# A change to a kernel

A Trainium2 kernel in raw Bass for eight cores. Each change is traced through the code before it is run; then its result is given, and at the end why.

## The inputs

From the reference program:

~~~python
D_MODEL = 2048
BATCH = 8
SEQ = 2048
DEPTH = 1
CHUNK = 64
SUB_CHUNK = 16
N_SUB = CHUNK // SUB_CHUNK
A_HEADS = 8
A_HEAD_DIM = 128
A_WIDTH = A_HEADS * A_HEAD_DIM
B_HEADS = 4
B_KEY_DIM = 128
B_VAL_DIM = 256
B_KEY_WIDTH = B_HEADS * B_KEY_DIM
B_VAL_WIDTH = B_HEADS * B_VAL_DIM
GK_RANK = 16
GATE_LOGIT_NORMALIZER = 16.0
IN_WIDTH = 4 * A_WIDTH + 2 * B_KEY_WIDTH + 2 * B_VAL_WIDTH + GK_RANK + 2 * D_MODEL
FFN_HIDDEN = -(-(8 * D_MODEL) // (3 * 256)) * 256
N_MOD = 6
EPS = 1e-6
kernel_name = "hgrn2_gla_parallel_hybrid_adaln"
def setup_inputs(seed: int = 0) -> dict:
    key = jax.random.key(seed)
    ks = jax.random.split(key, 20)
    D, L = D_MODEL, DEPTH
    def nrm(k, shape, s):
        return jax.random.normal(k, shape, jnp.float32) * s
    return {
        "x": nrm(ks[0], (BATCH, SEQ, D), 1.0),
        "c": nrm(ks[1], (BATCH, D), 1.0),
        "w_ada": nrm(ks[2], (L, D, N_MOD * D), 0.5 * D ** -0.5),
        "b_ada": nrm(ks[3], (L, N_MOD * D), 0.01),
        "norm1_w": 1.0 + nrm(ks[4], (L, D), 0.02),
        "w_in": nrm(ks[5], (L, D, IN_WIDTH), D ** -0.5),
        "w_gk2": nrm(ks[6], (L, GK_RANK, B_KEY_WIDTH), GK_RANK ** -0.5),
        "b_gk2": nrm(ks[7], (L, B_KEY_WIDTH), 0.01),
        "lb_param": nrm(ks[8], (L + 1, A_WIDTH), 0.5),
        "a_norm_w": 1.0 + nrm(ks[9], (L, A_HEAD_DIM), 0.02),
        "b_norm_w": 1.0 + nrm(ks[10], (L, B_VAL_DIM), 0.02),
        "w_up_a": nrm(ks[11], (L, A_WIDTH, D), A_WIDTH ** -0.5),
        "w_up_b": nrm(ks[12], (L, B_VAL_WIDTH, D), B_VAL_WIDTH ** -0.5),
        "w_o": nrm(ks[13], (L, D, D), D ** -0.5),
        "norm2_w": 1.0 + nrm(ks[14], (L, D), 0.02),
        "w_ffn_in": nrm(ks[15], (L, D, 2 * FFN_HIDDEN), D ** -0.5),
        "w_ffn_out": nrm(ks[16], (L, FFN_HIDDEN, D), FFN_HIDDEN ** -0.5),
        "final_norm_w": 1.0 + nrm(ks[17], (D,), 0.02),
    }
~~~

## The kernel

This version passes the check below. Parts that the changes do not touch are left out, as marked.

~~~python
import numpy as np
import concourse.bass as bass
import concourse.mybir as mybir
from concourse.bass_utils import run_bass_kernel_spmd
from contextlib import ExitStack
F32 = mybir.dt.float32
BF16 = mybir.dt.bfloat16
AF = mybir.ActivationFunctionType
ALU = mybir.AluOpType
D = 2048
T = 2048
ST = 1024
# ... lines 13 to 19 stand in the diff
SM_NF = 128
SM_LB0 = 144
SM_LB1 = 152
# ... lines 23 to 27 left out
HEADS = [('B', 0), ('A', 0), ('A', 1), ('B', 1), ('A', 2), ('A', 3), ('B', 2), ('A', 4), ('A', 5), ('B', 3), ('A', 6), ('A', 7)]
NSTEP = {'A': 8, 'B': 12, 'C': 8}
TAIL = {
# ... lines 31 to 37 stand in the diff
        self.h = h
        self.name = name
        self.n = 0
        self.marks = {}
    def up(self, key=None, by=1):
        self.n += by
        if key is not None:
            self.marks[key] = self.n
        return by
    def at(self, key):
        return self.marks.get(key, 1) if Count.counting else self.marks[key]
# ... lines 49 to 52 left out
        self.at = {}
class NoIns:
    def then_inc(self, sem, by=1):
        return self
class NoEngine:
    def wait_ge(self, sem, value):
        return None
# ... lines 60 to 63 left out
    def activation(self, *a, **k):
        return NoIns()
# ... lines 66 to 69 left out
    def scalar_tensor_tensor(self, *a, **k):
        return NoIns()
# ... lines 72 to 74 left out
        return NoIns()
    def memset(self, *a, **k):
        return NoIns()
# ... lines 78 to 84 stand in the diff
    smalls_d = din("smalls", [128, NSM])
    wgk2_d = din("wgk2", [128, 512])
    cst_d = din("cst", [128, 128 + 512 + 1024 + 512])
    w_ada_d = din("w_ada_l", [96, 128, 2048])
# ... lines 89 to 97 left out
    with es:
        R1b = es.enter_context(nc.sbuf_tensor("R1", [128, 64 * KB // 4], F32))
        R23b = es.enter_context(nc.sbuf_tensor("R23", [128, 94 * KB // 4], F32))
        WRb = es.enter_context(nc.sbuf_tensor("WR", [128, NSLOT * 4 * KB // 4], F32))
        CSb = es.enter_context(nc.sbuf_tensor("CS", [128, 21 * KB // 4], F32))
        PBb = es.enter_context(nc.psum_tensor("PB", [128, 4096], F32))
        def mem(base, off, n, dt, parts=128):
            size = n * (2 if dt == BF16 else 4)
            ap = base[0:parts, off // 4:(off + size) // 4]
# ... lines 107 to 109 left out
        def r23(off, n, dt, parts=128):
            return mem(R23b, off, n, dt, parts)
        def cs(off, n, dt, parts=128):
            return mem(CSb, off, n, dt, parts)
# ... lines 114 to 123 left out
        mod = cs(o, 96, F32); o += 384
        a1 = cs(o, 16, F32); o += 64
        a2 = cs(o, 16, F32); o += 64
# ... lines 127 to 141 left out
        def sm(c0, n=1):
            return smalls[:, c0:c0 + n]
# ... lines 144 to 210 left out
        def bank(b):
            return PBb[:, b * 512:(b + 1) * 512]
# ... lines 213 to 215 left out
        B_T, B_A, B_S, B_O = 4, 5, 6, 7
# ... lines 217 to 220 left out
        full = {b: sem(f"bank_full_{b}") for b in range(4, 8)}
        free = {b: sem(f"bank_read_{b}") for b in range(4, 8)}
        pe_sq = sem("squares_added")
        pe_ada = sem("modulation_part_done")
# ... lines 225 to 231 left out
        dve_mod = sem("modulation_columns_written")
# ... lines 233 to 246 left out
        wsem = [es.enter_context(nc.semaphore(f"weights_landed_{i}")) for i in range(NSLOT)]
# ... lines 248 to 268 left out
        def wait_evicted(e, key):
            u = pd.at[key]
            e.wait_ge(free_pd[pair_of(u)].h, level(u))
        def read_of(key):
            return free_pd[pair_of(pd.at[key])]
        def bank_use(b, key):
            banks[b].n += 1
            banks[b].at[key] = banks[b].n
        def wait_bank_free(e, b):
            if banks[b].n > 1:
                e.wait_ge(free[b].h, banks[b].n - 1)
        def wait_bank_read(e, b, key):
            e.wait_ge(free[b].h, banks[b].at[key])
# ... lines 282 to 289 left out
        def wait_loaded(e, key):
            i = ring.at.get(key, 0)
            e.wait_ge(wsem[i % NSLOT], 16 * (i // NSLOT + 1))
# ... lines 293 to 312 left out
        def pe_seven(e, key, prev, w1, w2, X, read_c, t1):
# ... lines 314 to 319 left out
            def part(name, out, lhs, rhs, first):
# ... lines 321 to 354 left out
        def pe_up(e, name, s, fc, hf, chunks):
# ... lines 356 to 362 left out
            ins.then_inc(full[4 + hf].h, full[4 + hf].up(key))
# ... lines 364 to 367 left out
        def pe_ada_part(e, blk, kq, c, sem_, key):
            wait_loaded(e, ('ada', blk, kq))
            w = slot_ap(('ada', blk, kq), 2048)
            for j in range(4):
                kc = kq * 4 + j
                ins = e.matmul(PBb[32 * j:32 * j + 32, c:c + 512], condw[:, kc * 32:kc * 32 + 32], w[:, j * 512:(j + 1) * 512],
                               start=kq == 0, stop=kq == 3)
            if kq < 3:
                ins.then_inc(pe_ada.h, pe_ada.up(('ada', blk, kq)))
            else:
                ins.then_inc(sem_.h, sem_.up(key))
        def pe_ada_turn(e, blk, out, sem_, key):
            rb = row_of(blk)
            for j in range(4):
                ins = e.matmul(out[:, j:j + 1], rb[:, j * 128:(j + 1) * 128], one_f, start=True, stop=True)
            ins.then_inc(sem_.h, sem_.up(key))
        def row_of(blk):
            return rowbuf[blk % 2 if blk < 8 else 0]
# ... lines 386 to 390 left out
        def pe_turn_pd(e, blk):
            wait_evicted(e, ('ada', blk))
# ... lines 393 to 419 left out
        def pe_transposes(e, src, key):
# ... lines 421 to 424 left out
            ins.then_inc(full[B_T].h, full[B_T].up(key))
        def pe_step(e, s, i, step):
# ... lines 427 to 436 left out
            elif step[0] == 'A':
# ... lines 438 to 449 left out
                ins.then_inc(full[B_A].h, full[B_A].up((step, s, i)))
            elif step[:2] == 'KV':
# ... lines 452 to 454 left out
                wait_bank_free(e, B_S)
                wait_bank_free(e, B_O)
# ... lines 457 to 464 left out
                ins.then_inc(full[B_O].h, full[B_O].up((step, s, i)))
            elif step[0] == 'O':
# ... lines 467 to 484 left out
                ins.then_inc(full[B_A].h, full[B_A].up((step, s, i)))
            elif step[0] == 'N':
# ... lines 487 to 493 left out
                ins.then_inc(full[nb].h, full[nb].up((step, s, i)))
        def kv_place(C, c, ci):
            if C == 64:
                return (B_S, B_O)[c % 2], ci // 2, c // 2, 64 * (c % 2), 64
            return (B_S, B_O)[ci // 2], ci % 2, c, 0, 128
        def pe_heads(e, s):
# ... lines 500 to 510 left out
            for i, (kind, h) in enumerate(HEADS):
                for slot in range(NSTEP[kind]):
# ... lines 513 to 518 left out
                    if s == 0 and (i, slot) in ADA_AT:
                        pe_ada_pd(e, blk)
                    elif s == 0 and (i, slot - 1) in ADA_AT:
                        pe_turn_pd(e, blk)
                        blk += 1
        def pe_merge(e, s):
# ... lines 525 to 537 left out
            back(0)
            back(1)
            for fc in range(2, 16):
# ... lines 541 to 565 stand in the diff
                    pe_half(e, ('o', s, fc, hf), ('o', s, fc), mg, hf,
                            each=(lambda kc: e.wait_ge(dve_mg.h, dve_mg.at(('mg', s, kc)))) if fc == 0 and hf == 0 else None)
                if fc > 0:
# ... lines 569 to 587 left out
        def wait_banks_45(e):
            e.wait_ge(free[B_T].h, banks[B_T].n)
            e.wait_ge(free[B_A].h, banks[B_A].n)
        def wait_banks_67(e):
            e.wait_ge(free[B_S].h, banks[B_S].n)
            e.wait_ge(free[B_O].h, banks[B_O].n)
        def pe_ffn(e, s, before):
# ... lines 595 to 603 left out
            def add_input():
                while todo:
                    c = todo.pop()
                    e.wait_ge(act_sq.h, act_sq.at(('n', c)))
                    pe_squares(e, slot_ap(('x', s + 1, 0, c), 1024), B_S, ('n', c), c == 0, c == 15)
            def ahead():
                for k in pull:
                    if k == 0:
                        wait_banks_67(e)
                    add_input()
                    if k < 16:
                        todo.append(k)
                    return
            for q in range(4):
# ... lines 618 to 624 stand in the diff
                            jj = q * 11 + kc
                            if jj < 3:
                                wait_evicted(e, ('fu', s, jj, hf))
                            else:
                                e.wait_ge(dve_seven.h, dve_seven.at((('f', s, jj), ('c21', 'out2')[hf])))
                        pe_half(e, ('fo', s, q, fc, hf), ('fo', s, q, fc), actT, hf, each=hidden if fc == 0 else None)
                    add_input()
                    if q == 3:
                        if fc == 1:
                            e.wait_ge(act_norm.h, act_norm.at(('rsD', s, 1)))
                        if fc > 0:
                            e.wait_ge(act_sq.h, act_sq.at(('g', s, fc - 1)))
# ... lines 637 to 733 left out
        def act_gk_low(e, s):
# ... lines 735 to 738 left out
            e.activation(out=gkl, in_=PBb[:, c:c + 1024], func=AF.Copy).then_inc(read_of(key).h, read_of(key).up(by=2))
        def act_step(e, s, i, step):
            S = set_of(i)
            dv, ne, C, nch = geom(i)
            if step in ('V0', 'V1', 'T1', 'K'):
                key = ('K', s, i) if step == 'T1' else (step, s, i)
                e.wait_ge(full[B_T].h, full[B_T].at(key))
                dst = S.VT[int(step[1])] if step[0] == 'V' else S.KT
                e.activation(out=dst, in_=pt_bf, func=AF.Copy).then_inc(free[B_T].h, free[B_T].up())
            elif step[0] == 'O':
# ... lines 749 to 756 left out
                e.wait_ge(full[B_A].h, full[B_A].at((step, s, i)))
                e.activation(out=o_sb[ec if ne > 1 else hf], in_=bank(B_A), func=AF.Copy).then_inc(act_tail.h, act_tail.up(('o', s, i, hf, ec)))
                e.activation(out=S.SQ[ec], in_=bank(B_A), func=AF.Square).then_inc(free[B_A].h, free[B_A].up())
            elif step[0] == 'N':
# ... lines 761 to 766 left out
                e.wait_ge(full[nb].h, full[nb].at((step, s, i)))
                e.activation(out=rstd_t, in_=bank(nb), func=AF.Ln, bias=EPS, scale=1.0 / dv).then_inc(free[nb].h, free[nb].up())
                wait_bank_read(e, nb, (step, s, i))
                e.activation(out=rstd_t, in_=rstd_t, func=AF.Exp, scale=-0.5).then_inc(act_tail.h, act_tail.up(('rstd', s, i, hf)))
        def act_heads(e, s):
            blk = 8
            for i, (kind, h) in enumerate(HEADS):
                for slot in range(NSTEP[kind]):
# ... lines 775 to 780 left out
                    if s == 0 and (i, slot) in ADA_AT:
                        act_row_pd(e, blk)
                        blk += 1
        def act_row_pd(e, blk):
            key = ('ada', blk)
            wait_product(e, key)
            c = (pd.at[key] % 4) * 512
            e.activation(out=row_of(blk), in_=PBb[:, c:c + 512], func=AF.Copy).then_inc(read_of(key).h, read_of(key).up())
        def act_merge(e, s):
            def sigmoid(name, fc):
# ... lines 791 to 793 left out
                elif fc == 0 and name == 'ma':
# ... lines 795 to 800 left out
            def gates7(fc):
# ... lines 802 to 804 left out
                elif fc == 2:
# ... lines 806 to 817 left out
            for slot in range(8):
                if slot in (2, 4, 6):
                    sigmoid(('ma', 'mb')[(slot // 2 - 1) % 2], (slot // 2 - 1) // 2)
                for step in TAIL['A'][slot]:
# ... lines 822 to 837 stand in the diff
        def act_out(e, s):
            for fc in range(10):
                if fc >= 2:
# ... lines 841 to 852 left out
        def act_norm2(e, s, hf, n):
            for _ in range(n):
                k = norm2_at.get(('act', s, hf), 0)
                norm2_at[('act', s, hf)] = k + 1
                if k == 0:
                    e.wait_ge(pe_sq.h, pe_sq.at(('o', s, 15, hf)))
                    act_rsqrt(e, H(rsD, hf), bank(B_T + hf), D, ('rsD', s, hf))
                elif k <= 16:
                    e.wait_ge(dve_res.h, dve_res.at(('tm', s, hf, k - 1)))
                    e.activation(out=H(h2[k - 1], hf), in_=tmE[(k - 1) % 4], func=AF.Identity, bias=col(mod, 48 + k - 1),
                                 scale=col(a2, k - 1)).then_inc(act_h.h, act_h.up(('h2', s, hf, k - 1)))
        def act_ffn(e, s):
# ... lines 865 to 881 left out
            def gate7(jj):
                X, key = seven_f, ('f', s, jj)
                if jj == 3:
                    wait_evicted(e, ('fu', s, 2, 1))
                elif jj > 4:
                    e.wait_ge(dve_seven.h, dve_seven.at((('f', s, jj - 2), 'out2')))
                act_p1(e, key, X.U2[jj % 2])
                e.wait_ge(product7.h, product7.at((key, 'P2')))
                if jj > 3:
                    e.wait_ge(dve_seven.h, dve_seven.at((('f', s, jj - 1), 'c21')))
                e.activation(out=sgA, in_=seven_bank(key, 0), func=AF.Silu).then_inc(act_seven.h, act_seven.up((key, 'c11')))
                e.wait_ge(dve_seven.h, dve_seven.at((key, 'c12')))
                e.activation(out=X.U2[jj % 2], in_=seven_bank(key, 3), func=AF.Silu).then_inc(act_seven.h, act_seven.up((key, 'c12')))
            one = iter(range(17)) if s + 1 < NST else iter(())
            two = iter(range(17, 33)) if s + 1 < NST else iter(())
            def ahead(parts):
                for k in parts:
                    if k < 16:
                        wait_loaded(e, ('x', s + 1, 0, k))
                        e.activation(out=slot_ap(('x', s + 1, 0, k), 1024), in_=slot_ap(('x', s + 1, 0, k), 1024, F32), func=AF.Square).then_inc(act_sq.h, act_sq.up(('n', k)))
                    elif k == 16:
                        e.wait_ge(pe_sq.h, pe_sq.at(('n', 15)))
                        act_rsqrt(e, pr, pr, D, ('rsN', s + 1))
                    else:
                        c = k - 17
                        e.wait_ge(dve_x.h, dve_x.at(('n', c)))
                        e.activation(out=hT[c], in_=slot_ap(('x', s + 1, 1, c), 1024, F32), func=AF.Identity, bias=col(mod, c),
                                     scale=col(a1, c)).then_inc(act_h.h, act_h.up(('h', s + 1, c)))
# ... lines 910 to 917 stand in the diff
                            e.wait_ge(pe_sq.h, pe_sq.at(('g', s, fc - 2)))
                        wait_evicted(e, ('fo', s, 3, fc, 1))
                        e.activation(out=sqG[fc % 2], in_=xres[fc], func=AF.Square).then_inc(act_sq.h, act_sq.up(('g', s, fc)))
                        ahead(two)
# ... lines 922 to 925 left out
        def scalar_program(e):
            e.wait_ge(csem['smalls'], 16)
            e.wait_ge(dve_small.h, dve_small.at('ones'))
            e.activation(out=condw.rearrange("p (k w) -> p k w", w=32)[:, :, 0:1], in_=sm(SM_CT, 16).rearrange("p (k o) -> p k o", o=1),
# ... lines 930 to 936 left out
            e.activation(out=nanw, in_=sm(SM_ANW), func=AF.Identity, scale=-1.0).then_inc(act_small.h, act_small.up('nanw'))
            e.activation(out=nbgk, in_=sm(SM_BGK, 4), func=AF.Identity, scale=-1.0).then_inc(act_small.h, act_small.up('nbgk'))
# ... lines 939 to 948 left out
            e.wait_ge(dve_mod.h, dve_mod.at('a1'))
            for c in range(0, 16, 2):
                e.wait_ge(dve_x.h, dve_x.at(('a', c)))
                e.activation(out=hT[c], in_=xall[c], func=AF.Identity, bias=col(mod, c), scale=col(a1, c)).then_inc(
# ... lines 953 to 960 left out
        def dve_turn(e, blk, src, rd):
            e.tensor_tensor(out=mod[:, 4 * blk:4 * blk + 4], in0=src, in1=sm(SM_BADA + 4 * blk, 4), op=ALU.add).then_inc(rd.h, rd.up())
# ... lines 963 to 967 left out
        def dve_front_part(e, s, i, slot):
# ... lines 969 to 971 left out
            if kind == 'A':
                if slot == 3:
                    for f in range(2):
                        wait_evicted(e, ('f', s, i, f))
                        e.tensor_scalar(out=H(F0, f), in0=H(F0, f), scalar1=col(fsc, h), scalar2=col(fof, h), op0=ALU.mult, op1=ALU.add).then_inc(
# ... lines 977 to 981 left out
                elif slot == 6:
                    for f in range(2):
                        e.wait_ge(act_front.h, act_front.at(('em', s, i, f)))
                        e.scalar_tensor_tensor(out=H(S.P, f), in0=H(F0, f), scalar=1.0, in1=H(F4, f), op0=ALU.subtract, op1=ALU.mult).then_inc(
                            dve_front.h, dve_front.up(('p', s, i, f)))
                    dve_decayed(e, s, i, 64)
                    for f in range(2):
                        wait_evicted(e, ('q', s, i, f))
                        e.tensor_tensor(out=H(S.Q, f), in0=H(F5, f), in1=H(F3, f), op=ALU.mult).then_inc(
                            dve_front.h, dve_front.up(('q', s, i, f)))
            else:
                if slot == 3:
# ... lines 994 to 996 left out
                    for f in range(2):
                        dve_self(e, dve_front)
                        v4 = H(F2, f).rearrange("p (b two t) -> p b two t", two=2, t=64)
                        e.tensor_tensor(out=v4[:, :, 1, :], in0=v4[:, :, 1, :], in1=v4[:, :, 0, 63:64].broadcast_to([128, 4, 64]),
                                        op=ALU.add).then_inc(dve_front.h, dve_front.up(('scan', s, i, f)))
                elif slot in (4, 5):
# ... lines 1003 to 1005 left out
                    e.tensor_tensor(out=H(S.P, hf), in0=pd_ap(key), in1=H(F4, hf), op=ALU.mult).then_inc(read_of(key).h, read_of(key).up())
                elif slot in (6, 7):
# ... lines 1008 to 1012 left out
                    e.scalar_tensor_tensor(out=H(S.Q, hf), in0=pd_ap(key), scalar=128.0 ** -0.5, in1=H(F3, hf), op0=ALU.mult, op1=ALU.mult).then_inc(
# ... lines 1014 to 1018 left out
        def dve_decayed(e, s, i, C):
# ... lines 1020 to 1023 left out
            for f in range(2):
# ... lines 1025 to 1028 left out
                e.tensor_tensor(out=chunks(H(S.KD, f)), in0=chunks(H(S.P, f)), in1=end.broadcast_to([128, nch, C]), op=ALU.mult).then_inc(
# ... lines 1030 to 1032 left out
        def dve_step(e, s, i, step):
            S = set_of(i)
            dv, ne, C, nch = geom(i)
            if step[0] == 'A':
                hf = int(step[1])
                e.wait_ge(full[B_A].h, full[B_A].at((step, s, i)))
                e.tensor_tensor(out=mask_buf(i, hf), in0=bank(B_A), in1=m2 if C == 64 else m128, op=ALU.mult).then_inc(free[B_A].h, free[B_A].up())
            elif step[:2] == 'KV':
# ... lines 1041 to 1045 left out
                e.wait_ge(full[B_O].h, full[B_O].at((step, s, i)))
# ... lines 1047 to 1051 left out
                for ci in range(nch):
# ... lines 1053 to 1055 left out
                    ins = e.scalar_tensor_tensor(out=state(ci + 1), in0=state(ci), scalar=col(S.ebl, c), in1=bank(bk)[:, sl * dv:(sl + 1) * dv],
                                                 op0=ALU.mult, op1=ALU.add)
                    if last[bk] == ci:
                        ins.then_inc(free[bk].h, free[bk].up())
# ... lines 1060 to 1068 left out
        def dve_norm(e, s, i, hf):
# ... lines 1070 to 1072 left out
            for ec in range(ne):
                e.wait_ge(act_tail.h, act_tail.at(('rstd', s, i, hf)))
                dve_self(e, dve_y)
                e.tensor_tensor(out=t_t, in0=o_sb[ec if ne > 1 else hf], in1=rstd_t, op=ALU.mult).then_inc(dve_y.h, dve_y.up())
                dve_self(e, dve_y)
                wait_evicted(e, ('g%d' % ec, s, i, 1))
                nw = nanw if kind == 'A' else col(sm(SM_BNW, 2), ec)
                y = yT[h] if kind == 'A' else yT[8 + 2 * h + ec]
                e.scalar_tensor_tensor(out=H(y, hf), in0=t_t, scalar=nw, in1=H(S.G[ec], hf), op0=ALU.mult, op1=ALU.mult).then_inc(
                    dve_y.h, dve_y.up(('y', s, i, hf, ec)))
        def dve_heads(e, s):
            blk = 8
            due = []
            for i, (kind, h) in enumerate(HEADS):
                for slot in range(NSTEP[kind]):
# ... lines 1088 to 1093 left out
                    if i > 0:
                        for step in TAIL[HEADS[i - 1][0]][slot] if slot < 8 else ():
                            dve_step(e, s, i - 1, step)
                            if step[0] == 'N':
# ... lines 1098 to 1107 stand in the diff
        def dve_s(e, key, w1, w2, X, name):
            a11, a12 = slot_ap(w1, 2048)[:, 0:1024], slot_ap(w1, 2048)[:, 1024:2048]
            a21, a22 = slot_ap(w2, 2048)[:, 0:1024], slot_ap(w2, 2048)[:, 1024:2048]
# ... lines 1111 to 1114 left out
            elif name == 'S1':
                out, x, y, op = a21, a21, a22, ALU.add
                e.wait_ge(dve_sum.h, dve_sum.at((key, 'S3')))
            elif name == 'S2':
# ... lines 1119 to 1124 left out
        def dve_u2(e, key, X, n):
            e.wait_ge(act_seven.h, act_seven.at((key, 'p1')))
            e.wait_ge(product7.h, product7.at((key, 'P6')))
            e.tensor_tensor(out=X.U2[n % 2], in0=seven_bank(key, 1), in1=X.U2[n % 2], op=ALU.add).then_inc(dve_seven.h, dve_seven.up((key, 'u2')))
        def dve_u3(e, key, X, n):
            e.wait_ge(product7.h, product7.at((key, 'P7')))
            dve_self(e, dve_seven)
            e.tensor_tensor(out=X.U3, in0=seven_bank(key, 2), in1=X.U2[n % 2], op=ALU.add).then_inc(dve_seven.h, dve_seven.up((key, 'u3')))
        def dve_c22(e, key, X):
            e.wait_ge(product7.h, product7.at((key, 'P5')))
            e.wait_ge(dve_seven.h, dve_seven.at((key, 'u3')))
            e.tensor_tensor(out=X.U3, in0=seven_bank(key, 3), in1=X.U3, op=ALU.add).then_inc(dve_seven.h, dve_seven.up((key, 'c22')))
        def dve_c21(e, key, X, n, mark):
            e.wait_ge(product7.h, product7.at((key, 'P4')))
            e.tensor_tensor(out=seven_bank(key, 2), in0=seven_bank(key, 2), in1=X.U2[n % 2], op=ALU.add).then_inc(dve_seven.h, dve_seven.up((key, mark)))
        def dve_c12(e, key, X, n):
            e.wait_ge(product7.h, product7.at((key, 'P3')))
            e.tensor_tensor(out=seven_bank(key, 3), in0=seven_bank(key, 3), in1=X.U2[n % 2], op=ALU.add).then_inc(dve_seven.h, dve_seven.up((key, 'c12')))
# ... lines 1143 to 1159 left out
        def dve_merge(e, s):
            due = []
            for slot in range(8):
                while due:
                    dve_norm(e, s, *due.pop(0))
                for step in TAIL['A'][slot]:
                    dve_step(e, s, 11, step)
                    if step[0] == 'N':
                        due.append((11, int(step[1])))
            def up(name, fc):
                for hf in range(2):
                    dst = H(Fw[2 * (fc % 3) + (name == 'ub')], hf)
                    if fc < 2:
                        wait_evicted(e, ('mb' if name == 'ub' else 'ma', s, fc, 1))
                    else:
                        e.wait_ge(act_seven.h, act_seven.at((('m', s, fc), 'c12')))
                    key = (name, s, fc, hf)
                    e.wait_ge(full[4 + hf].h, full[4 + hf].at(key))
                    e.tensor_tensor(out=dst, in0=bank(4 + hf), in1=dst, op=ALU.mult).then_inc(free[4 + hf].h, free[4 + hf].up())
            def merged(fc):
# ... lines 1180 to 1182 left out
                e.tensor_tensor(out=mg[fc], in0=Fw[2 * (fc % 3)], in1=Fw[2 * (fc % 3) + 1], op=ALU.add).then_inc(
# ... lines 1184 to 1190 left out
            dve_t(e, key, X, 'T2', X.WT['T3'], X.W11, ALU.add)
# ... lines 1192 to 1201 left out
            for fc in range(2, 16):
                dve_gates7(e, s, fc)
                if fc > 2:
# ... lines 1205 to 1220 stand in the diff
                wait_product(e, ('o', s, fc, 1))
                key = ('o', s, fc, 0)
                e.wait_ge(xsem[fc], 16 * (s + 2))
                e.scalar_tensor_tensor(out=xres[fc], in0=pd_ap(key, 1024), scalar=gt, in1=xres[fc], op0=ALU.mult, op1=ALU.add).then_inc(
                    read_of(key).h, read_of(key).up(by=2))
            else:
# ... lines 1227 to 1229 left out
                e.scalar_tensor_tensor(out=H(xres[fc], hf), in0=pd_ap(key), scalar=gt, in1=H(xres[fc], hf), op0=ALU.mult, op1=ALU.add).then_inc(
                    read_of(key).h, read_of(key).up())
        def dve_norm2(e, s, hf, n):
            for _ in range(n):
                k = norm2_at.get(('dve', s, hf), 0)
                norm2_at[('dve', s, hf)] = k + 1
                if 1 <= k <= 16:
# ... lines 1237 to 1242 left out
                    e.tensor_tensor(out=tmE[c % 4], in0=H(xres[c], hf), in1=H(rsD, hf), op=ALU.mult).then_inc(dve_res.h, dve_res.up(('tm', s, hf, c)))
        def dve_ffn(e, s):
            def times(j, hf=None):
                if hf is None:
# ... lines 1247 to 1249 left out
                    e.tensor_tensor(out=actT[j % 11], in0=pd_ap(key, 1024), in1=sg, op=ALU.mult).then_inc(read_of(key).h, read_of(key).up(by=2))
                else:
# ... lines 1252 to 1254 left out
                    e.tensor_tensor(out=H(actT[j], hf), in0=pd_ap(key), in1=H(sg, hf), op=ALU.mult).then_inc(read_of(key).h, read_of(key).up())
            X = seven_f
            first = ('f', s, 3)
            def sums(jj, *names):
                for name in names:
                    dve_s(e, ('f', s, jj), ('fg', s, jj), ('fu', s, jj), X, name)
            def out2(jj):
                key = ('f', s, jj)
                e.wait_ge(act_seven.h, act_seven.at((key, 'c12')))
                e.wait_ge(dve_seven.h, dve_seven.at((key, 'c22')))
                e.tensor_tensor(out=H(actT[jj % 11], 1), in0=X.U3, in1=X.U2[jj % 2], op=ALU.mult).then_inc(dve_seven.h, dve_seven.up((key, 'out2')))
            def pair7(jj, begins, ends):
# ... lines 1267 to 1270 left out
                sums(jj, 'S4')
                dve_u3(e, key, X, jj)
                if not ends:
                    sums(jj + 1, 'S3', 'S1')
                dve_c22(e, key, X)
                if not ends:
                    sums(jj + 1, 'S2')
                dve_c21(e, key, X, jj, 'c21 sum')
                e.wait_ge(act_seven.h, act_seven.at((key, 'c11')))
                e.wait_ge(dve_seven.h, dve_seven.n)
                e.tensor_tensor(out=H(actT[jj % 11], 0), in0=seven_bank(key, 2), in1=sgA, op=ALU.mult).then_inc(dve_seven.h, dve_seven.up((key, 'c21')))
                dve_c12(e, key, X, jj)
                if ends:
                    out2(jj)
            for hf in range(2):
                for t in range(6):
# ... lines 1287 to 1290 left out
                    elif t == 1:
                        e.wait_ge(act_h.h, act_h.at(('h2', s, 1, 15)))
                        dve_t(e, first, X, 'T3', X.W22, X.W12, ALU.subtract)
                    elif t == 2:
                        e.wait_ge(dve_sum.h, dve_sum.at((first, 'T3')))
                        dve_t(e, first, X, 'T2', X.WT['T3'], X.W11, ALU.add)
                    elif t == 3:
                        e.wait_ge(dve_sum.h, dve_sum.at((first, 'T2')))
                        dve_t(e, first, X, 'T4', X.W21, X.WT['T2'], ALU.subtract)
                    elif t == 4:
                        sums(3, 'S3', 'S1', 'S2')
                    elif t == 5:
                        dve_t(e, first, X, 'T1', X.W12, X.W11, ALU.subtract)
            pull = iter(range(16)) if s + 1 < NST else iter(())
            def ahead():
                for c in pull:
                    if c == 0:
                        e.wait_ge(act_norm.h, act_norm.at(('rsN', s + 1)))
                    wait_loaded(e, ('x', s + 1, 1, c))
                    xc = slot_ap(('x', s + 1, 1, c), 1024, F32)
                    e.tensor_tensor(out=xc, in0=xc, in1=pr, op=ALU.mult).then_inc(dve_x.h, dve_x.up(('n', c)))
                    return
# ... lines 1313 to 1320 stand in the diff
                    if q < 3 and fc == 14:
                        sums(q * 11 + 11, 'S3', 'S1', 'S2')
                    if q == 3:
                        ahead()
            e.wait_ge(act_norm.h, act_norm.at(('rsG', s)))
            for fc in range(16):
                wait_evicted(e, ('fo', s, 3, fc, 1))
                e.scalar_tensor_tensor(out=xres[fc], in0=xres[fc], scalar=sm(SM_NF + fc), in1=rsG, op0=ALU.mult, op1=ALU.mult).then_inc(
                    dve_out.h, dve_out.up(('out', s, fc)))
        def vector_program(e):
# ... lines 1331 to 1336 left out
            e.tensor_tensor(out=lbt, in0=sm(SM_LB0, 8), in1=sm(SM_LB1, 8), op=ALU.subtract).then_inc(dve_small.h, dve_small.up('lbt'))
            e.wait_ge(act_small.h, act_small.at('fsc'))
            e.tensor_tensor(out=fof, in0=lb, in1=fsc, op=ALU.add).then_inc(dve_small.h, dve_small.up('fof'))
# ... lines 1340 to 1342 left out
            wait_evicted(e, ('turn', 7))
            wait_evicted(e, ('turn', 6))
            e.scalar_tensor_tensor(out=a1, in0=mod[:, 16:32], scalar=1.0, in1=sm(SM_N1, 16), op0=ALU.add, op1=ALU.mult).then_inc(
                dve_mod.h, dve_mod.up('a1'))
            e.wait_ge(act_norm.h, act_norm.at(('rsA',)))
            for c in range(16):
                e.tensor_tensor(out=xall[c], in0=xall[c], in1=rsA, op=ALU.mult).then_inc(dve_x.h, dve_x.up(('a', c)))
            dve_self(e, dve_mod)
            for c in range(1, 16, 2):
                e.wait_ge(dve_x.h, dve_x.at(('a', c)))
                e.tensor_scalar(out=hT[c], in0=xall[c], scalar1=col(a1, c), scalar2=col(mod, c), op0=ALU.mult, op1=ALU.add).then_inc(
# ... lines 1354 to 1370 left out
        def load(e, key, src, n, sem_, last, dt=BF16):
            i = ring.n
            ring.n += 1
            ring.at[key] = i
            if i >= NSLOT:
                c, k = through[i - NSLOT]
                e.wait_ge(c.h, c.at(k))
            e.dma_start(out=slot_ap(key, n, dt), in_=src).then_inc(wsem[i % NSLOT], 16)
            through.append((sem_, last))
        def load_seven(e, key, src, of):
            load(e, key, src, 2048, product7, (of, 'P3'))
        def load_up(e, key, src):
            load(e, key, src, 1024, full[5], (*key, 1))
        def load_tile(e, key, src, n=2048):
            last = (*key, 1)
            load(e, key, src, n, full_pd[pair_of(pd.at[last])], last)
        def load_ada(e, blk, sem_, key):
            for kq in range(4):
                load(e, ('ada', blk, kq), w_ada_d[blk * 4 + kq], 2048, pe_ada if kq < 3 else sem_, ('ada', blk, kq) if kq < 3 else key)
        def gpsimd_program(e):
# ... lines 1391 to 1394 left out
            for blk in range(8):
                load_ada(e, blk, full_pd[pair_of(pd.at[('ada', blk)])], ('ada', blk))
            for s in range(NST):
                blk = 8
                for i, (kind, h) in enumerate(HEADS):
# ... lines 1400 to 1403 left out
                    for n, (name, at) in enumerate(tiles):
                        load_tile(e, (name, s, i), w_in_d[at])
                        if s == 0 and (i, 2 * n) in ADA_AT:
                            load_ada(e, blk, full_pd[pair_of(pd.at[('ada', blk)])], ('ada', blk))
# ... lines 1408 to 1415 left out
                back(1)
                for fc in range(2, 16):
                    load_seven(e, ('ma', s, fc), w_in_d[56 + fc], ('m', s, fc))
# ... lines 1419 to 1428 stand in the diff
                one = iter(range(17)) if s + 1 < NST else iter(())
                two = iter(range(17, 33)) if s + 1 < NST else iter(())
                def ahead(parts):
                    for k in parts:
                        if k < 16:
                            load(e, ('x', s + 1, 0, k), xT[k, :, (s + 1) * ST:(s + 2) * ST], 1024, pe_sq, ('n', k), F32)
                        elif k > 16:
                            c = k - 17
                            load(e, ('x', s + 1, 1, c), xT[c, :, (s + 1) * ST:(s + 2) * ST], 1024, act_h, ('h', s + 1, c), F32)
                        return
                for t in range(6):
                    load_tile(e, (('fg', 'fu')[t % 2], s, t // 2), w_fi_d[(t % 2) * 44 + t // 2])
                for q in range(4):
                    for j in range(3 if q == 0 else 0, 11):
# ... lines 1443 to 1449 stand in the diff
                            ahead(two)
        def sync_program(e):
# ... lines 1452 to 1456 left out
            for s in range(NST):
# ... lines 1458 to 1461 left out
                for fc in range(8, 16):
                    if fc == 8:
                        e.wait_ge(full[5].h, full[5].at(('ua', s, 15, 1)))
# ... lines 1465 to 1553 left out
~~~

## The check

Each version is built for the chip and then run in the instruction-level simulator with its race detector on. The run must end, and the outputs must be finite and agree with the reference within bounds. A version can fail by a data race, a semaphore race, a deadlock, NaN or inf, wrong values, a read of memory that it has not written, or a refusal by the build. The simulator fills memory that was never written with NaN and refuses most reads of bytes that still belong to an earlier tile.

## Change 1, to the kernel above

~~~diff
--- before.py
+++ after.py
@@ -13,7 +13,7 @@
 NST = T // ST
 EPS = 1e-6
 KB = 1024
-NSLOT = 7
+NSLOT = 10
 SM_BADA = 0
 SM_N1 = 96
 SM_N2 = 112
@@ -31,7 +31,20 @@
     'A': [['T1'], ['A0', 'KV0'], ['A1'], ['O00', 'KV1'], ['N0'], ['O10'], ['N1'], []],
     'B': [['A0', 'KV0'], ['A1'], ['O00'], ['O01', 'KV1'], ['N0'], ['O10'], ['O11'], ['N1']],
 }
-ADA_AT = [(1, 0), (2, 0), (3, 0), (3, 8), (4, 0), (5, 0), (6, 0), (6, 8), (7, 0), (8, 0), (9, 0), (9, 8), (10, 0)]
+ADA_AT = [(1, 0), (2, 4), (3, 8), (5, 0), (6, 4), (7, 4), (9, 0), (10, 0)]
+def ada_steps(blk, counts):
+    steps, n = {}, 0
+    for at, parts in counts:
+        mine = steps.setdefault(at, [])
+        for _ in range(parts):
+            if n % 4 == 0 and n > 0:
+                mine.append(('turn', blk + n // 4 - 1))
+            mine.append(('part', blk + n // 4, n % 4))
+            n += 1
+    mine.append(('turn', blk + n // 4 - 1))
+    return steps
+ADA_MERGE = ada_steps(16, [(2, 2), (3, 2)] + [(fc, 1) for fc in range(4, 16)] + [(16, 0)])
+ADA_FFN = ada_steps(20, [(3, 3), (4, 3), (5, 2), (6, 2), (7, 2), (8, 2), (9, 2), (10, 0)])
 OWN = {'A': {6: ['V0']}, 'B': {8: ['V0'], 9: ['V1'], 10: ['K']}, 'C': {}}
 class Count:
     def __init__(self, h, name):
@@ -78,7 +91,7 @@
     def dma_start(self, *a, **k):
         return NoIns()
 def build_nc():
-    nc = bass.Bass("TRN2", target_bir_lowering=False)
+    nc = bass.Bass("TRN2", target_bir_lowering=False, dynamic_dma_scratch_size=4096)
     def din(name, shape):
         return nc.dram_tensor(name, list(shape), F32, kind="ExternalInput").ap()
     xT = din("xT", [16, 128, T])
@@ -541,25 +554,47 @@
                 pe_seven(e, ('m', s, fc), ('m', s, fc - 1) if fc > 2 else None, ('ma', s, fc), ('mb', s, fc), seven_m, act_seven, fc == 2)
                 if fc > 2:
                     back(fc - 1)
-                    if s == 0:
-                        pe_ada_merge(e, fc)
+                if s == 0:
+                    pe_ada_steps(e, ADA_MERGE[fc])
             back(15)
             if s == 0:
-                pe_ada_merge(e, 16)
-        def ada_merge(fc):
-            return 21 + (fc - 4) // 4, (fc - 4) % 4
-        def pe_ada_merge(e, fc):
-            blk, kq = ada_merge(fc)
-            if fc > 4 and kq == 0:
-                bank_use(B_O, ('turn', blk - 1))
-                wait_bank_free(e, B_O)
-                wait_bank_read(e, B_S, ('ada', blk - 1))
-                pe_ada_turn(e, blk - 1, bank(B_O), full[B_O], ('turn', blk - 1))
-            if 4 <= fc < 16:
-                if kq == 0:
-                    bank_use(B_S, ('ada', blk))
-                    wait_bank_free(e, B_S)
-                pe_ada_part(e, blk, kq, B_S * 512, full[B_S], ('ada', blk))
+                pe_ada_steps(e, ADA_MERGE[16])
+        def pe_ada_steps(e, steps):
+            for step in steps:
+                blk = step[1]
+                if step[0] == 'turn':
+                    bank_use(B_O, ('turn', blk))
+                    wait_bank_free(e, B_O)
+                    wait_bank_read(e, B_S, ('ada', blk))
+                    pe_ada_turn(e, blk, bank(B_O), full[B_O], ('turn', blk))
+                else:
+                    kq = step[2]
+                    if kq == 0:
+                        bank_use(B_S, ('ada', blk))
+                        wait_bank_free(e, B_S)
+                    pe_ada_part(e, blk, kq, B_S * 512, full[B_S], ('ada', blk))
+        def act_ada_steps(e, steps):
+            for step in steps:
+                if step[0] == 'turn':
+                    blk = step[1]
+                    e.wait_ge(full[B_S].h, full[B_S].at(('ada', blk)))
+                    e.activation(out=row_of(blk), in_=bank(B_S), func=AF.Copy).then_inc(free[B_S].h, free[B_S].up())
+        def dve_ada_steps(e, steps):
+            for step in steps:
+                if step[0] == 'turn':
+                    blk = step[1]
+                    e.wait_ge(full[B_O].h, full[B_O].at(('turn', blk)))
+                    dve_turn(e, blk, bank(B_O)[:, 0:4], free[B_O])
+                    if blk == 19:
+                        wait_bank_read(e, B_O, ('turn', blk))
+                        e.scalar_tensor_tensor(out=a2, in0=mod[:, 64:80], scalar=1.0, in1=sm(SM_N2, 16), op0=ALU.add, op1=ALU.mult).then_inc(
+                            dve_mod.h, dve_mod.up('a2'))
+        def load_ada_steps(e, steps):
+            for step in steps:
+                if step[0] == 'part':
+                    _, blk, kq = step
+                    load(e, ('ada', blk, kq), w_ada_d[blk * 4 + kq], 2048, pe_ada if kq < 3 else full[B_S],
+                         ('ada', blk, kq) if kq < 3 else ('ada', blk))
         def pe_out(e, s):
             for fc in range(10):
                 for hf in range(2):
@@ -618,7 +653,10 @@
                 for j in range(3 if q == 0 else 0, 11):
                     jj = q * 11 + j
                     pe_seven(e, ('f', s, jj), ('f', s, jj - 1) if j > 0 and jj > 3 else None, ('fg', s, jj), ('fu', s, jj), seven_f, dve_seven, jj == 3)
-                    ahead()
+                    if q > 0:
+                        ahead()
+                    elif s == 0:
+                        pe_ada_steps(e, ADA_FFN[jj])
                 for fc in range(16):
                     for hf in range(2):
                         def hidden(kc, q=q, hf=hf):
@@ -822,16 +860,11 @@
                     act_step(e, s, 11, step)
             sigmoid('mb', 1)
             for fc in range(2, 16):
-                if s == 0 and fc > 4 and ada_merge(fc)[1] == 0:
-                    act_row_merge(e, ada_merge(fc)[0] - 1)
+                if s == 0:
+                    act_ada_steps(e, ADA_MERGE[fc])
                 gates7(fc)
             if s == 0:
-                act_row_merge(e, 23)
-        def act_row_merge(e, blk):
-            if blk > 21:
-                e.wait_ge(full[B_O].h, full[B_O].at(('turn', blk - 1)))
-            e.wait_ge(full[B_S].h, full[B_S].at(('ada', blk)))
-            e.activation(out=row_of(blk), in_=bank(B_S), func=AF.Copy).then_inc(free[B_S].h, free[B_S].up())
+                act_ada_steps(e, ADA_MERGE[16])
         def act_p1(e, key, dst):
             e.wait_ge(product7.h, product7.at((key, 'P1')))
             e.activation(out=dst, in_=seven_bank(key, 0), func=AF.Copy).then_inc(act_seven.h, act_seven.up((key, 'p1')))
@@ -910,8 +943,11 @@
                     return
             for q in range(4):
                 for j in range(3 if q == 0 else 0, 11):
+                    if q == 0 and s == 0:
+                        act_ada_steps(e, ADA_FFN[j])
                     gate7(q * 11 + j)
-                    ahead(one)
+                    if q > 0:
+                        ahead(one)
                 for fc in range(16):
                     if q == 3:
                         if fc >= 2:
@@ -1098,10 +1134,6 @@
                                 due.append((i - 1, int(step[1])))
                     if s == 0 and (i, slot - 1) in ADA_AT:
                         dve_turn_pd(e, blk)
-                        if blk == 19:
-                            wait_evicted(e, ('turn', blk))
-                            e.scalar_tensor_tensor(out=a2, in0=mod[:, 64:80], scalar=1.0, in1=sm(SM_N2, 16), op0=ALU.add, op1=ALU.mult).then_inc(
-                                dve_mod.h, dve_mod.up('a2'))
                         blk += 1
         def dve_t(e, key, X, name, a, b, op):
             e.tensor_tensor(out=X.WT[name], in0=a, in1=b, op=op).then_inc(dve_sum.h, dve_sum.up((key, name)))
@@ -1205,16 +1237,13 @@
                     up('ub', fc - 1)
                     up('ua', fc - 1)
                     merged(fc - 1)
-                if s == 0 and fc > 4 and ada_merge(fc)[1] == 0:
-                    dve_turn_merge(e, ada_merge(fc)[0] - 1)
+                if s == 0:
+                    dve_ada_steps(e, ADA_MERGE[fc])
             up('ub', 15)
             up('ua', 15)
             merged(15)
             if s == 0:
-                dve_turn_merge(e, 23)
-        def dve_turn_merge(e, blk):
-            e.wait_ge(full[B_O].h, full[B_O].at(('turn', blk)))
-            dve_turn(e, blk, bank(B_O)[:, 0:4], free[B_O])
+                dve_ada_steps(e, ADA_MERGE[16])
         def dve_out_part(e, s, fc, hf):
             gt = col(mod, 32 + fc)
             if fc < 10:
@@ -1313,8 +1342,12 @@
             for q in range(4):
                 for j in range(3 if q == 0 else 0, 11):
                     pair7(q * 11 + j, j == 0 or q * 11 + j == 3, j == 10)
+                    if q == 0 and s == 0:
+                        dve_ada_steps(e, ADA_FFN[j])
                 for fc in range(16):
                     wait_product(e, ('fo', s, q, fc, 1))
+                    if s == 0 and q == 0 and fc % 4 == 0:
+                        wait_bank_read(e, B_O, ('turn', 20 + fc // 4))
                     key = ('fo', s, q, fc, 0)
                     e.scalar_tensor_tensor(out=xres[fc], in0=pd_ap(key, 1024), scalar=col(mod, 80 + fc), in1=xres[fc], op0=ALU.mult, op1=ALU.add).then_inc(
                         read_of(key).h, read_of(key).up(by=2))
@@ -1419,10 +1452,8 @@
                     load_seven(e, ('mb', s, fc), w_in_d[72 + fc], ('m', s, fc))
                     if fc > 2:
                         back(fc - 1)
-                    if s == 0 and fc >= 4:
-                        blk, kq = ada_merge(fc)
-                        load(e, ('ada', blk, kq), w_ada_d[blk * 4 + kq], 2048, pe_ada if kq < 3 else full[B_S],
-                             ('ada', blk, kq) if kq < 3 else ('ada', blk))
+                    if s == 0:
+                        load_ada_steps(e, ADA_MERGE[fc])
                 back(15)
                 for fc in range(16):
                     load_tile(e, ('o', s, fc), w_o_d[fc])
@@ -1443,7 +1474,10 @@
                         jj = q * 11 + j
                         load_seven(e, ('fg', s, jj), w_fi_d[jj], ('f', s, jj))
                         load_seven(e, ('fu', s, jj), w_fi_d[44 + jj], ('f', s, jj))
-                        ahead(one)
+                        if q > 0:
+                            ahead(one)
+                        elif s == 0:
+                            load_ada_steps(e, ADA_FFN[jj])
                     for fc in range(16):
                         load_tile(e, ('fo', s, q, fc), w_fo_d[fc, :, q * 1408:(q + 1) * 1408], 1408)
                         if q == 3:
~~~

### Trace

1. The diff in order.
- `NSLOT` 7 to 10: WR grows from 28 to 40 KiB, with three more `weights_landed_` semaphores.
- `ADA_AT` drops from 13 to 8 entries. `ada_steps` builds `ADA_MERGE` (from block 16) and `ADA_FFN` (from block 20).
- `bass.Bass` gains `dynamic_dma_scratch_size=4096`.
- `pe_merge`, `act_merge` and `dve_merge` use step lists. Banks are B_S=6 and B_O=7; the semaphores are `full` and `free`. The ACT wait on `('turn', blk - 1)` goes.
- `pe_ffn`, ACT's and DVE's ffn loops and the loader run `ADA_FFN` in q=0 when s=0. `ahead` moves to q>0.
- `a2` moves from the heads to turn 19 in the merge. A DVE wait on turns 20 to 23 guards the `col(mod, 80 + fc)` reads.

2. Space. The printed bases are 64+94+40+21 = 219 KiB, or 224256 bytes. The Trainium skill's SBUF page gives 224 KiB active per partition, with 16 KiB normally reserved for DMA descriptors. If the new argument is that reservation in bytes, 229376-4096, about 220 KiB, remains, a little under 1 KiB spare. The old sum was 207 KiB against 208, the same margin, so the two sizes agree.

3. Do the blocks cover 24? The start takes 0..7 and the heads 8..15. The merge has 2+2+12 = 16 parts, blocks 16..19. The FFN has 3+3+2·5 = 16 parts, blocks 20..23. Columns 64:80 come from blocks 16..19, so `a2` after turn 19 reads them all. `wait_bank_read(e, B_O, ('turn', blk))` precedes it, and `free[B_O]` is cumulative. Coverage is complete.

4. Merge lists by hand. fc=2: parts 16.0, 16.1. fc=3: 16.2, 16.3. fc=4: n=4, so turn 16 and then 17.0. fc=8: turn 17, 18.0. fc=12: turn 18, 19.0. fc=16: turn 19 only. Each turn comes first in its list, so the ACT wait at fc=4 (`full[B_S]` at `('ada', 16)`), placed before `gates7(4)`, needs parts that PE issued after `pe_seven(3)`. PE can reach that point without ACT's fc=4 work. No cycle here.

5. Is the dropped ACT wait a race on `rowbuf[0]`? ACT rewrites the row for blk after `full[B_S]` reaches `('ada', blk)`. On PE, turn blk-1 precedes part blk.0 in the list, and part blk.3 makes the increment. The Trainium skill's TensorE page states that MATMULs start and complete in program order, so the turn's read of the row is over by then. In the other direction, PE's turn waits with `wait_bank_read(e, B_S, ('ada', blk))`, which ACT's row copy increments. Both directions are ordered.

6. Ring order. In the FFN the loader issues fg3, fu3, 20.0, 20.1, 20.2, fg4, fu4, 20.3, 21.0, 21.1. PE consumes `pe_seven(3)`, three parts, `pe_seven(4)`, then 20.3 and the rest. Orders match. A load waits for the entry ten places earlier, and fg4 sits five places after fg3, so its predecessor is older than fg3. No slot cycle arises.

7. FFN lists by hand. jj=3: 20.0, 20.1, 20.2, leaving n=3. jj=4: the first part has n%4=3, so it is 20.3; then n=4 gives turn 20, 21.0, 21.1. jj=5: 21.2, 21.3. jj=6: turn 21, 22.0, 22.1. jj=7: 22.2, 22.3. jj=8: turn 22, 23.0, 23.1. jj=9: 23.2, 23.3. jj=10: turn 23. Only jj=4 has its block's last part and its turn in the same list.

8. Can ACT meet its wait at jj=4? The ACT loop runs `act_ada_steps(e, ADA_FFN[j])` and then `gate7(q * 11 + j)`. At j=4 the list holds turn 20, so ACT stops at `e.wait_ge(full[B_S].h, full[B_S].at(('ada', 20)))`. The increment comes from part 20.3, through `ins.then_inc(sem_.h, sem_.up(key))`. PE issues that part after `pe_seven(e, ('f', s, 4), ...)`. The question is whether `pe_seven(4)` can finish without `gate7(4)`.

9. What `pe_seven(4)` needs. Its waits are in lines left out, but the readers fix them. `act_p1` copies `seven_bank(key, 0)` after P1; later the same bank is read after P2 as input to the Silu. P1 must be copied alone before P2 adds to it. Likewise `dve_u3` reads bank 2 after P7, and `dve_c21` reads bank 2 again after P4. `dve_c22` reads bank 3 after P5, and `dve_c12` reads bank 3 after P3. So P4 must follow u3 and P3 must follow c22. `dve_u2` waits for `act_seven.at((key, 'p1'))`, u3 follows u2, and c22 waits for u3. Hence P2, P3 and P4 of jj=4 all need ACT's `'p1'` for jj=4.

10. Could those products be deferred into `pe_seven(5)`? The `prev` argument might suggest it. However, the loop ends at j=10 and PE goes on to the `fo` products, whose `hidden` waits for `'c21'` and `'out2'` of every jj from 3 on, and the next quarter starts with `prev` None. No printed flush follows j=10, so each call issues its own seven products; `prev` serves waits on bank reads.

11. Could `'p1'` of jj=4 come earlier on ACT? `act_p1(e, key, X.U2[jj % 2])` is called within `gate7(jj)`, and `gate7(3)` works only on key 3. It therefore comes after the blocked wait on the same in-order queue. The cycle: ACT waits for 20.3; PE has 20.3 behind the products of jj=4; those wait for `'p1'` of jj=4 directly and through DVE's u2 and u3; `'p1'` is behind ACT's wait.

12. The remaining places. `ahead` from q=1 has 33 trips for 17 items, enough before q=3. `wait_bank_read(e, B_O, ('turn', 20 + fc // 4))` covers the four `mod` columns of each group. Neither affects the cycle.

13. Weighing. The space sum is close but fits, and the row buffer is ordered by PE. The cycle at jj=4 depends on no timing, since it lies in program order on PE and ACT. Expected: the s=0 FFN stops at its second seven-product tile.

Verdict before the run: it deadlocks (chance of passing: 5 in 100).

### Result

The version deadlocked.

~~~text
DeadlockException: Deadlock detected!
simulate(): machine quiescent with 5 timeline(s) still parked — deadlock:
  Core 0: ACT waits for PE, PE waits for ACT.
  Core 0: ACT is stuck at I-22452 (EventSemaphore, just before kernel.py:581): bank_full_6 (Sem106) is 16 and must be >= 17. PE I-6583 (Matmult, kernel.py:386) would add 1, but comes 41 instructions after I-6542, where PE is stuck; 15 more instructions would add to it.
  Core 0: PE is stuck at I-6542 (EventSemaphore, just before kernel.py:335): part_read_by_scalar (Sem131) is 73 and must be >= 74. ACT I-22455 (Activation, kernel.py:870) would add 1, but comes 3 instructions after I-22452, where ACT is stuck; 312 more instructions would add to it.
  Core 0: DVE is stuck at I-26297 (EventSemaphore, just before kernel.py:1160): part_read_by_scalar (Sem131) is 73 and must be >= 74. ACT I-22455 (Activation, kernel.py:870) would add 1, but comes 3 instructions after I-22452, where ACT is stuck; 312 more instructions would add to it.
  Core 0: PL is stuck at I-31278 (EventSemaphore, just before kernel.py:1411): part_product_done (Sem130) is 108 and must be >= 112. PE I-6550 (Matmult, kernel.py:335) would add 1, but comes 8 instructions after I-6542, where PE is stuck; 661 more instructions would add to it.
  Core 0: SP is stuck at I-32249 (EventSemaphore, just before kernel.py:1502): output_scaled (Sem129) is 0 and must be >= 1. DVE I-27588 (TensorScalarPtr, kernel.py:1361) would add 1, but comes 1291 instructions after I-26297, where DVE is stuck; 31 more instructions would add to it.
~~~

## Trying a fix

Steps 7 to 11 found it: `bank_full_6` needs 17, block 20's increment, behind PE's stalled products; `part_read_by_scalar` needs 74, `'p1'`, three instructions behind ACT's wait. The repair must finish 20.3 in list 3; moving one count there keeps ACT's and `ADA_MERGE`'s shared order.

~~~diff
--- before.py
+++ after.py
@@ -45,5 +45,5 @@
     return steps
 ADA_MERGE = ada_steps(16, [(2, 2), (3, 2)] + [(fc, 1) for fc in range(4, 16)] + [(16, 0)])
-ADA_FFN = ada_steps(20, [(3, 3), (4, 3), (5, 2), (6, 2), (7, 2), (8, 2), (9, 2), (10, 0)])
+ADA_FFN = ada_steps(20, [(3, 4), (4, 2), (5, 2), (6, 2), (7, 2), (8, 2), (9, 2), (10, 0)])
 OWN = {'A': {6: ['V0']}, 'B': {8: ['V0'], 9: ['V1'], 10: ['K']}, 'C': {}}
 class Count:
~~~

The sum stays 4 + 6·2 = 16. Turns 20 to 23 fall in lists 4, 6, 8 and 10, each after its block's last part in an earlier list. The ring now has fg4 six places after fg3, still waiting for an entry older than fg3, while fg5 still waits for fg3. Space is unchanged. The remaining risk is a hidden race on the row buffer or `condw` in the FFN, whose placements are left out; it seems small. Chance of passing: 86 in 100.

The patched version passed the check.

The run confirms that moving part 20.3 into list 3 removes the cycle, and that the later FFN work, the `ahead` items moved to q > 0 and the space pass the check too; the patched version was not run on a chip. The patch cures the fault. It adds no wait and gives up no part of the change: one part moves from tile 4 to tile 3. `ADA_MERGE` needs no mending. Finishing 20.3 in list 3 was not the only possible repair: with one part in list 4, `ada_steps` would put turn 20 in list 5, and ACT's wait would again come one tile after the part; that form was not run.

## Why change 1 failed

The rule comes from the program order in the code: ACT may wait before a tile only for parts that PE issues before that tile, since PE's list follows `pe_seven`, which needs ACT's `'p1'` of the same tile, and ACT's list precedes the gate work that makes it. Before the change, `ada_merge` put each block's last part one `fc` ahead of its row copy, and the FFN held no such parts.

A chip would hang as well: the TensorE page of the Trainium skill has ScalarE strict FIFO and MATMULs in program order, and the cycle needs no timing.

The trace in hindsight. The trace's forecast was right. Steps 8 to 11 decided it, after step 7 had picked out the only list holding a last part together with its turn.

Steps 9 and 10 rested on left-out lines of `pe_seven`, inferring that products of tile 4 need `'p1'` and are not deferred. The result confirms the dependence: PE is parked on the count that ACT's Activation I-22455 would add. Step 2's space sum was conditional on the meaning of the scratch argument; the build accepted the sizes, so the space fitted. Step 5's ordering of the row buffer was not tested to the end in the failing run; the patched version keeps those lines and passes with the race detector on.

To carry over. When parts of one engine's side work are spread over the tiles of a main loop, write out each list and check that, where the producer's tile needs the consumer's step for that tile, a consumer which waits before that step needs only parts the producer issues before that tile.
